# A change to a kernel

A Trainium2 kernel in raw Bass. Each change is traced through the code before it is run; then its result is given, and at the end why.

## The inputs

From the reference program:

~~~python
D_MODEL = 1024
BATCH = 1
SEQ = 512
DEPTH = 1
GLA_HEADS = 4
GLA_QK = D_MODEL // 2
GLA_V = D_MODEL
GLA_DK = GLA_QK // GLA_HEADS
GLA_DV = GLA_V // GLA_HEADS
GLA_LOWRANK = 16
GLA_LOGIT_NORM = 16.0
HGRN_EXPAND = 128
HGRN_HEADS = D_MODEL // HGRN_EXPAND
HGRN_K = D_MODEL
HGRN_V = D_MODEL
HGRN_DV = HGRN_V // HGRN_HEADS
D_FF = ((8 * D_MODEL // 3 + 255) // 256) * 256
CONV_W = 3
CHUNK = 64
EPS = 1e-6
IN_SIZES = (GLA_QK, GLA_QK, GLA_V, GLA_V, GLA_LOWRANK,
            HGRN_K, HGRN_K, HGRN_V, HGRN_V, D_MODEL, D_MODEL)
D_IN = sum(IN_SIZES)
kernel_name = "hybrid_gla_hgrn2_convffn_adaln"
_drawn_inputs = setup_inputs
def setup_inputs(seed: int = 0) -> dict:
    key = jax.random.key(seed)
    ks = jax.random.split(key, 20)
    def nrm(k, shape, scale):
        return jax.random.normal(k, shape, jnp.float32) * scale
    return {
        "x": nrm(ks[0], (BATCH, SEQ, D_MODEL), 1.0),
        "c": nrm(ks[1], (BATCH, D_MODEL), 1.0),
        "w_ada": nrm(ks[2], (DEPTH, D_MODEL, 6 * D_MODEL), 0.5 * D_MODEL ** -0.5),
        "b_ada": nrm(ks[3], (DEPTH, 6 * D_MODEL), 0.02),
        "norm_mix_w": 1.0 + nrm(ks[4], (DEPTH, D_MODEL), 0.02),
        "w_in": nrm(ks[5], (DEPTH, D_MODEL, D_IN), D_MODEL ** -0.5),
        "w_gk2": nrm(ks[6], (DEPTH, GLA_LOWRANK, GLA_QK), GLA_LOWRANK ** -0.5),
        "b_gk2": nrm(ks[7], (DEPTH, GLA_QK), 0.1),
        "gla_norm_w": 1.0 + nrm(ks[8], (DEPTH, GLA_DV), 0.02),
        "hgrn_lb": nrm(ks[9], (DEPTH + 1, HGRN_K), 0.1),
        "hgrn_norm_w": 1.0 + nrm(ks[10], (DEPTH, HGRN_DV), 0.02),
        "w_out": nrm(ks[11], (DEPTH, D_MODEL, D_MODEL), D_MODEL ** -0.5),
        "norm_ffn_w": 1.0 + nrm(ks[12], (DEPTH, D_MODEL), 0.02),
        "w_up": nrm(ks[13], (DEPTH, D_MODEL, 2 * D_FF), D_MODEL ** -0.5),
        "conv_w": nrm(ks[14], (DEPTH, CONV_W, 2 * D_FF), CONV_W ** -0.5),
        "conv_b": nrm(ks[15], (DEPTH, 2 * D_FF), 0.02),
        "w_down": nrm(ks[16], (DEPTH, D_FF, D_MODEL), D_FF ** -0.5),
        "final_norm_w": 1.0 + nrm(ks[17], (D_MODEL,), 0.02),
    }
def setup_inputs(seed=0):
    import zlib
    import numpy as np
    out = dict(_drawn_inputs(seed))
    spreads = {}
    factors = {'b_ada': 2.736,
     'norm_mix_w': 8.0,
     'w_gk2': 2.728,
     'b_gk2': 8.0,
     'gla_norm_w': 27.145,
     'hgrn_lb': 8.0,
     'hgrn_norm_w': 22.985,
     'norm_ffn_w': 22.748,
     'conv_b': 21.99,
     'final_norm_w': 8.503}
    for name, (base, spread) in spreads.items():
        noise = np.random.default_rng([zlib.crc32(name.encode()), seed]).standard_normal(out[name].shape)
        drawn = base * np.exp(spread * noise) if base else spread * noise
        out[name] = __import__('jax').numpy.asarray(drawn.astype(out[name].dtype))
    for name, factor in factors.items():
        out[name] = (out[name] * factor).astype(out[name].dtype)
    return out
~~~

## The kernel

This version passes the check below. Parts that the changes do not touch are left out, as marked.

~~~python
from contextlib import ExitStack
import concourse.bass as bass
from concourse import mybir
F32 = mybir.dt.float32
F32R = mybir.dt.float32r
BF16 = mybir.dt.bfloat16
U32 = mybir.dt.uint32
ALU = mybir.AluOpType
ACT = mybir.ActivationFunctionType
P = 128
D = 1024
T = 512
KT = D // P
# ... lines 14 to 28 left out
HF, HI, HG, MA, MB = (HQ + i * D for i in range(1, 6))
# ... lines 30 to 32 left out
UNITS_FIRST = VALUES + [(GQ, P), (GK, P)] + REST
UNITS = [(GQ, P), (GK, P)] + VALUES + REST
NU = len(UNITS)
U_MIX = 0
# ... lines 37 to 40 left out
RING, RAW = 6, 3
# ... lines 42 to 45 left out
B_PROJ, B_MISC, B_STATE, B_O = 0, 2, 4, 6
V_BANKS = (0, 1, 4, 5)
OUT_BANKS = (0, 1, 4, 5)
TAKE_AFTER = (1, 3)
MISC_Z = 2
MISC_T = (2, 2, 3)
MISC_S = (3, 3, 2)
O_B = (6, 7, 2, 3)
GROUP_STATES = 3 * (TT - 1)
CARRIED = (TT - 1) * P
EARLY, EARLIER = 3 * P, 2 * P
# ... lines 57 to 65 stand in the diff
def raw_slot(u):
    return (u - AHEAD) % RAW
def raw_count(u):
    return (u - AHEAD) // RAW + 1
def act_count(n):
    return n + 1 if n < S_HQ else n - 1
def dve_count(n):
    return n - S_A + 1
def freed(n, first):
    m = n - RING
    if first and m < 4:
# ... lines 77 to 91 left out
def build(nc, x, c, w_ada, b_ada, norm_mix_w, w_in, w_gk2, b_gk2, gla_norm_w, hgrn_lb, hgrn_norm_w,
          w_out, norm_ffn_w, w_up, conv_w, conv_b, w_down, final_norm_w, out):
    ctx = ExitStack()
    with ctx:
        def sem(name):
            return ctx.enter_context(nc.semaphore(name))
# ... lines 98 to 103 left out
        w_hi = sb("w_hi", [P, RING, KT, P], F32R)
        w_lo = sb("w_lo", [P, RING, KT, P], F32R)
        h_hi = sb("h_hi", [P, KT, T], F32R)
        h_lo = sb("h_lo", [P, KT, T], F32R)
        vecs = sb("vecs", [P, 3 * P])
        ada = sb("ada", [P, 48])
        ident = sb("ident", [P, P])
        ones = sb("ones", [P, P])
        cols = sb("cols", [P, 64])
        eps_c, one_c = cols[:, 0:1], cols[:, 1:2]
        c_act = cols[:, 2:10]
        a_mix = cols[:, 10:18]
        lb, omlb = cols[:, 18:26], cols[:, 26:34]
        a_ffn = cols[:, 34:42]
# ... lines 118 to 123 stand in the diff
        lrT = sb("lrT", [P, T])
        gk2 = sb("gk2", [P, T])
        gk2_g = sb("gk2_g", [P, P])
        scan_mask = sb("scan_mask", [P, T], BF16)
        causal = sb("causal", [P, P])
        init = ExitStack()
        si = sbuf(init)
        xT = si("xT", [P, KT, T])
        rows = si("rows", [P, 3, P])
        c_row = si("c_row", [KT, P])
        c_rep = si("c_rep", [P, KT, 32])
        w_lr = si("w_lr", [P, KT, 32])
        x_tok = si("x_tok", [P, TT, D])
        w_first = si("w_first", [P, KT, 4, P])
        xs = si("xs", [P, 2, T])
        ada_w0 = si("ada_w0", [P, 2, KT, 2, 2 * P])
        ada_row = si("ada_row", [P, P])
# ... lines 141 to 145 left out
        ada_w = sm("ada_w", [P, 2, D])
        ada_acc = sm("ada_acc", [P, D])
# ... lines 148 to 177 left out
        hres_tok = sf("hres_tok", [P, TT, D])
# ... lines 179 to 181 left out
        fw_b = sf("fw_b", [P, D])
        p0_hi = sf("p0_hi", [P, T], F32R)
        p0_lo = sf("p0_lo", [P, T], F32R)
        gf_b = sf("gf_b", [P, D])
        gf_dram = nc.dram_tensor("gf_dram", [D], F32, kind="Internal").ap()
        xT_dram = nc.dram_tensor("xT_saved_dram", [P, KT, T], F32, kind="Internal").ap()
        ps = ctx.enter_context(nc.psum_tensor("ps", [P, 8, T], F32))
# ... lines 189 to 191 left out
        w_first_in = [sem(f"w_first_in{i}") for i in range(PIECES)]
# ... lines 193 to 196 left out
        ada0_in = [sem(f"ada0_in{i}") for i in range(PIECES)]
# ... lines 198 to 202 left out
        const_made = sem("const_made")
# ... lines 204 to 216 left out
        xs_made = sem("xs_made")
        w_lr_zero = sem("w_lr_zero")
        gk2_zero = sem("gk2_zero")
        lr_done = sem("lr_done")
        lr_taken = sem("lr_taken")
        ada0_summed = sem("ada0_summed")
        ada0_row_made = sem("ada0_row_made")
        ada0_turned = sem("ada0_turned")
        ada0_made = sem("ada0_made")
        stack_made = sem("stack_made")
# ... lines 227 to 232 stand in the diff
        lo_made = sem("lo_made")
        proj_done = sem("proj_done")
        taken_act = sem("taken_act")
        taken_dve = sem("taken_dve")
        ada_used = sem("ada_used")
        ada_made = sem("ada_made")
        gk2_made = sem("gk2_made")
        z_done = sem("z_done")
        z_made = sem("z_made")
        soft_step = sem("soft_step")
# ... lines 243 to 303 left out
        win_v, wout_v, wup_v, wada_v = map(unit_view, (w_in, w_out, w_up, w_ada))
# ... lines 305 to 312 left out
            if w == 0:
                return ps[:, B_STATE + t // 2, (t % 2) * 2 * P:(t % 2 + 1) * 2 * P]
            return ps[:, B_STATE + w - 1, t * P:(t + 1) * P]
        def by_chunk(ap, odd):
            return ap.rearrange("p (t c i) -> p t c i", c=2, i=CHUNK)[:, :, odd]
        def one_per_tile(h, odd, t0):
            d = decay[:, h].rearrange("p (t c) -> p t c", c=2)
            return d[:, t0:t0 + TT - 1, odd:odd + 1].to_broadcast([P, TT - 1, CHUNK])
        block = ctx.enter_context(nc.Block())
        @block.sync
# ... lines 323 to 331 stand in the diff
            for i in range(PIECES):
                if i >= 2:
# ... lines 334 to 343 stand in the diff
                    sp.wait_ge(lo_made, free)
                sp.dma_start(raw[:, raw_slot(u)], src).then_inc(raw_in[raw_slot(u)], 16)
            def ada_loads(g, ms):
                for m in ms:
                    if isinstance(g, int) and m == 0:
                        sp.wait_ge(proj_done, 1)
                    elif not (isinstance(g, int) and m < 2):
                        sp.wait_ge(ada_used, g * 8 + m - 1)
                    sp.dma_start(ada_w[:, m % 2], wada_v[:, m, bass.ds(g * D + 2 * D, D)]
                                 ).then_inc(ada_in[m % 2], 16)
            def group_loads(g, first):
                for n in range(NU):
                    c0, step = (UNITS_FIRST if first else UNITS)[n]
                    u = U_MIX + n
                    ada_loads(g, (ADA_LOADS_FIRST if first else ADA_LOADS).get(n, ()))
                    if first and n == S_A:
                        sp.dma_start(gnw_b[:], gla_norm_w.to_broadcast([P, 2 * P])).then_inc(nw_in, 16)
                        sp.dma_start(hnw_b[:], hgrn_norm_w.to_broadcast([P, P])).then_inc(nw_in, 16)
                    if not (first and n < AHEAD):
                        load(u, win_v[:, :, bass.ds(g * step + c0, P)],
                             None if first and n < AHEAD + RAW else g * NU + u - RAW + 1)
                    if first and n == AHEAD + 1:
                        sp.wait_ge(xT_made_act, 2)
                        sp.wait_ge(xT_made_dve, X_DVE)
                        sp.dma_start(xT_dram, xT[:]).then_inc(xT_out, 16)
# ... lines 369 to 371 left out
            with sp.Fori(1, GROUPS) as g:
                group_loads(g, False)
            for j in range(KT):
                load(U_OUT + j, wout_v[:, :, j * P:(j + 1) * P], U_OUT + j - RAW + 1)
                if j == 2:
                    sp.wait_ge(o_done, 3 * GROUPS)
                    sp.wait_ge(rn_made, 2 * GROUPS)
                    sp.dma_start(hres[:], xT_dram).then_inc(xT_back, 16)
                if j == 5:
                    sp.wait_ge(m_lo_made, M_LO[-1])
                    sp.dma_start(fw_b[:], final_norm_w.rearrange("(a d) -> a d", a=1).to_broadcast([P, D])
                                 ).then_inc(fw_in, 16)
            with sp.Fori(0, 7) as r:
# ... lines 385 to 391 left out
            with sp.Fori(0, 3) as r:
# ... lines 393 to 398 left out
            for t in range(TT - 1):
                sp.wait_ge(fin_made, t + 1)
                sp.dma_start(out[0, t * P:(t + 1) * P, :].rearrange("p (a b) -> p a b", b=T), prod[:, 4 + 2 * t:6 + 2 * t]).then_inc(out_done, 16)
            for half, made in ((1, fin_last_dve), (0, fin_last_act)):
                sp.wait_ge(made, 1)
                d = slice(half * T, (half + 1) * T)
                sp.dma_start(out[0, (TT - 1) * P:T, d], prod[:, 4 + 2 * (TT - 1) + half]).then_inc(out_done, 16)
            sp.wait_ge(out_done, 16 * (TT + 1))
        @block.gpsimd
        def _(pool):
            pool.memset(ones[:], 1.0).then_inc(const_made, 1)
            pool.memset(ident[:], 0.0).then_inc(const_made, 1)
            pool.wait_ge(const_made, 2)
            pool.affine_select(out=ident[:], in_=ident[:], compare_op=ALU.not_equal, fill=1.0, base=0,
                               pattern=[[-1, P]], channel_multiplier=1).then_inc(const_made, 1)
# ... lines 414 to 416 left out
            row(V_BADA, b_ada[0].rearrange("(r p) -> r p", p=P), 48)
            row(V_NMIX, norm_mix_w[0].rearrange("(r p) -> r p", p=P), 8)
# ... lines 419 to 428 left out
            pool.dma_start(w_lr[:, :, 0:LOWRANK], win_v[:, :, GLR:GLR + LOWRANK]).then_inc(w_lr_in, 16)
# ... lines 430 to 459 left out
            def both(g, t):
                pool.wait_ge(y_made, g * 3 * TT + TT + 2 * t + 2)
                pool.tensor_tensor(gate[:, t], gate[:, t], gate[:, TT + t], ALU.add).then_inc(summed, 1)
# ... lines 463 to 481 left out
            pool.dma_start(gf_dram.rearrange("(k p) -> p k", p=P), ada[:, 40:48],
# ... lines 483 to 485 left out
            pool.dma_start(gf_b[:], gf_dram.rearrange("(a d) -> a d", a=1).to_broadcast([P, D])).then_inc(gf_in, 16)
# ... lines 487 to 496 left out
        def _(act):
            def split_hi(u, count, free):
# ... lines 499 to 501 left out
                act.activation(w_hi[:, slot(u)].rearrange("p k c -> p (k c)"),
                               raw[:, raw_slot(u)].rearrange("p k c -> p (k c)"), ACT.Copy).then_inc(hi_made, 1)
            def split_hi_g(g, n):
                u = U_MIX + n
                first = isinstance(g, int) and g == 0
                split_hi(u, (g * (NU // RAW) + raw_count(u)) * 16,
                         None if first and n < RING else g * NU + freed(n, first))
            act.wait_ge(cols_made, 3)
            act.activation(cols[:, 62:63], one_c, ACT.Sigmoid).then_inc(start_act, 1)
            act.wait_ge(c_turned, 1)
            act.activation(c_act, ps[:, 1, 0:KT], ACT.Sigmoid).then_inc(start_act, 1)
            act.activation(cols[:, 61:62], one_c, ACT.Sqrt).then_inc(start_act, 1)
            def ada0_take(i):
                act.wait_ge(ada0_summed, i + 1)
# ... lines 516 to 524 stand in the diff
            def last_turn_taken(half):
                act.wait_ge(x_turned, 2 * TT - 1 + half)
                act.activation(xT[:, 4 * half:4 * half + 4, (TT - 1) * P:], ps[:, 4 + half].rearrange("p (k c) -> p k c", c=P),
                               ACT.Copy).then_inc(xT_made_act, 1)
            for t in range(TT):
                act.wait_ge(x_in[t], 16)
                if t:
                    act.wait_ge(start_act, t + 3)
                act.activation(xs[:].rearrange("p a b -> p (a b)"), x_tok[:, t], ACT.Square,
                               accum_out=ssq[:, t:t + 1]).then_inc(start_act, 1)
                if t == 0:
                    ada0_take(0)
                if t == 2:
                    roots(0, 2, 3)
            last_turn_taken(0)
            roots(2, 4, 5)
            act.wait_ge(vecs_made, 1)
            act.activation(vecs[:, P:3 * P], ps[:, 0, P:3 * P], ACT.Copy).then_inc(vecs_made, 1)
            first_hi(0)
            for k in range(KT):
                act.wait_ge(xs_made, k + 1)
                act.activation(h_hi[:, k], xs[:, k % 2], ACT.Identity, bias=ada[:, k:k + 1]).then_inc(h_hi_made, 1)
                if k == 0:
# ... lines 548 to 554 stand in the diff
            act.wait_ge(start_dve, 8)
            act.activation(lbt[:, 1:3].rearrange("p a k -> p (a k)"), lbt[:, 1:3].rearrange("p a k -> p (a k)"),
                           ACT.Exp).then_inc(start_act, 1)
            act.wait_ge(lr_done, 1)
            act.activation(lrT[:, :], ps[:, B_MISC], ACT.Copy).then_inc(lr_taken, 1)
            def exps(g, h, inv):
                s = h % 2
                act.wait_ge(d_made, g * 6 + 2 * h + 2)
                if h == 2:
                    act.wait_ge(o_done, g * 3 + 1)
                else:
# ... lines 566 to 578 left out
            def take_kT(g, h):
                act.wait_ge(turned, g * 3 + h + 1)
                act.wait_ge(u_done, g * 3 + (1 if h == 2 else 0))
                act.activation(kT[:, h % 2, 0:TT - 1].rearrange("p t c -> p (t c)"), ps[:, MISC_T[h], 0:CARRIED], ACT.Copy
# ... lines 583 to 591 left out
            def hgrn_rms(g):
# ... lines 593 to 600 left out
                act.activation(cols[:, 62:63], one_c, ACT.Sigmoid)
# ... lines 602 to 607 left out
            def take_merged(g):
                act.wait_ge(xT_out, 16)
                act.wait_ge(mt_done, g * TT + TT)
                for i in range(2):
                    act.activation(merged[:, bass.ds(g * 2 + i, 1), :].rearrange("p a t -> p (a t)"),
                                   ps[:, B_STATE + i], ACT.Copy).then_inc(merged_made, 1)
            def merged_hi(ks, tok, n):
                act.wait_ge(merged_made, 6)
                act.wait_ge(proj_done, U_OUT - NU + n + 1)
                act.activation(h_hi[:, ks, tok], merged[:, ks, tok], ACT.Copy).then_inc(m_hi_made, 1)
            def group(g, first, last):
                v0 = 0 if first else 2
                q0 = 4 if first else 0
                for n in range(NU):
# ... lines 622 to 651 left out
                    bank = ps[:, V_BANKS[n] if first and n < 4 else B_PROJ + (U_MIX + n) % 2]
                    if v0 <= n < v0 + 4:
                        act.activation(v[:, n - v0], bank, ACT.Copy).then_inc(taken_act, 1)
                    elif n == q0:
                        act.wait_ge(qq_made, g * 6)
                        act.activation(qry[:, 1], bank, ACT.Copy).then_inc(taken_act, 1)
                    elif n == q0 + 1:
                        act.wait_ge(kk_made, g * 6)
                        act.activation(key[:, 1], bank, ACT.Copy).then_inc(taken_act, 1)
                    elif n in (6, 7):
# ... lines 662 to 667 left out
                        act.activation(lg[:, i], bank, ACT.Sigmoid).then_inc(sig_made, 1)
                        act.activation(key[:, i], bank, ACT.Sigmoid, scale=-1.0).then_inc(taken_act, 1)
                    elif S_HQ <= n < S_B:
                        act.wait_ge(qq_made, g * 6 + 2)
                        act.activation(qry[:, n - S_HQ], bank, ACT.Sigmoid).then_inc(sig_made, 1)
                    else:
# ... lines 674 to 678 left out
                        act.activation(sg[:, j % 2], bank, ACT.Sigmoid).then_inc(taken_act, 1)
# ... lines 680 to 689 left out
            for k in (6, 7):
                act.activation(h_hi[:, k], ps[:, B_STATE + k - 6], ACT.Copy).then_inc(m_hi_made, 1)
            split_hi(U_OUT + 4, 16 * raw_count(U_OUT + 4), U_OUT)
            split_hi(U_OUT + 5, 16 * raw_count(U_OUT + 5), U_OUT)
            act.activation(cols[:, 62:63], one_c, ACT.Ln).then_inc(start_act, 1)
            for j in range(KT):
# ... lines 696 to 700 left out
                act.activation(prod[:, KT + j], hres[:, j], ACT.Copy, scale=a_ffn[:, j:j + 1]).then_inc(ha_made, 1)
# ... lines 702 to 704 left out
            act.activation(rn2[:], ps[:, B_MISC], ACT.Ln, bias=eps_c, scale=1.0 / D).then_inc(rn2_step, 1)
            act.wait_ge(rn2_step, 1)
            act.activation(rn2[:], rn2[:], ACT.Exp, scale=-0.5).then_inc(rn2_step, 1)
            for k in range(KT):
                act.wait_ge(n_made, k + 1)
                act.activation(h_hi[:, k], n_tmp[:, k % 2], ACT.Identity, bias=ada[:, 24 + k:25 + k]
# ... lines 711 to 713 left out
            def conv_unit(r, m):
# ... lines 715 to 719 left out
                act.activation(conv[:, m], ps[:, m], ACT.Identity, bias=vecs[:, bass.ds(ch + V_CONVB, 1)],
                               scale=vecs[:, bass.ds(ch + V_TAP2, 1)]).then_inc(conv_a, 1)
# ... lines 722 to 734 left out
            def prod_hi(r, f, free, dst=None):
                act.wait_ge(prod_made, r * 6 + f + 1)
                act.wait_ge(proj_done, free)
                act.activation(dst if dst is not None else h_hi[:, f % 6], prod[:, bass.ds(r * 6 + f, 1), :].rearrange("p a t -> p (a t)"),
                               ACT.Copy).then_inc(p_hi_made, 1)
            act.wait_ge(prod_made, 19)
            for m in range(2):
# ... lines 742 to 747 left out
                act.activation(conv[:, m], ps[:, m], ACT.Identity, bias=vecs[:, V_CONVB + ch:V_CONVB + ch + 1],
                               scale=vecs[:, V_TAP2 + ch:V_TAP2 + ch + 1]).then_inc(conv_a, 1)
# ... lines 750 to 758 left out
            act.activation(cols[:, 62:63], one_c, ACT.Sqrt).then_inc(start_act, 1)
            for t in range(TT):
# ... lines 761 to 765 left out
                act.activation(frs[:, t:t + 1], frs[:, t:t + 1], ACT.Sqrt, scale=float(D)).then_inc(fsq_made, 1)
                act.wait_ge(fsq_made, 3 * t + 3)
                if t < TT - 1:
                    act.wait_ge(fin_weighed, 2 * t + 2)
                    weighed = prod[:, 4 + 2 * t:6 + 2 * t].rearrange("p a b -> p (a b)")
                    act.activation(weighed, weighed, ACT.Copy, scale=frs[:, t:t + 1]
                                   ).then_inc(fin_made, 1)
                else:
                    act.wait_ge(fin_weighed, 2 * t + 1)
                    act.activation(prod[:, 4 + 2 * t], prod[:, 4 + 2 * t], ACT.Copy, scale=frs[:, t:t + 1]
                                   ).then_inc(fin_last_act, 1)
        @block.vector
        def _(dve):
            def split_lo(u, count):
                dve.wait_ge(hi_made, count)
                dve.tensor_tensor(w_lo[:, slot(u)].rearrange("p k c -> p (k c)"),
                                  raw[:, raw_slot(u)].rearrange("p k c -> p (k c)"),
                                  w_hi[:, slot(u)].rearrange("p k c -> p (k c)").bitcast(F32),
                                  ALU.subtract).then_inc(lo_made, 1)
            dve.memset(rows[:], 0.0).then_inc(rows_zero, 1)
            dve.memset(cols[:, 0:1], EPS).then_inc(cols_made, 1)
            dve.memset(cols[:, 1:2], 1.0).then_inc(cols_made, 1)
            dve.memset(qscale, float(SCALE2) ** 0.5).then_inc(cols_made, 1)
            dve.wait_ge(start_act, 2)
            dve.tensor_tensor(c_act, ps[:, 1, 0:KT], c_act, ALU.mult).then_inc(start_dve, 1)
# ... lines 791 to 806 stand in the diff
                if k >= 2:
                    dve.wait_ge(h_full_made, k - 1)
                    dve.wait_ge(h_lo_made, k - 1)
                dve.scalar_tensor_tensor(out=xs[:, k % 2], in0=xT[:, k], scalar=a_mix[:, k:k + 1], in1=ps[:, 6],
                                         op0=ALU.mult, op1=ALU.mult).then_inc(xs_made, 1)
            def h_rest(k):
                dve.wait_ge(h_hi_made, k + 1)
                dve.scalar_tensor_tensor(out=h_lo[:, k], in0=xs[:, k % 2], scalar=ada[:, k:k + 1],
# ... lines 815 to 824 stand in the diff
                                ps[:, 2 + (2 * t + half) % 4].rearrange("p (k c) -> p k c", c=P)
                                ).then_inc(xT_made_dve, 1)
            def inverses(a, b, count):
                dve.wait_ge(start_act, count)
                dve.tensor_scalar(rst[:, a:b], ssq[:, a:b], 1.0 / D, EPS, ALU.mult, ALU.add).then_inc(start_dve, 1)
                dve.wait_ge(start_dve, 2 + a)
                dve.reciprocal(rst[:, a:b], rst[:, a:b]).then_inc(start_dve, 1)
            def diagonals(a, b, count):
                dve.wait_ge(start_act, count)
# ... lines 834 to 839 stand in the diff
            inverses(0, 2, 5)
            for half in range(2):
                turn_taken(2, half)
            dve.wait_ge(vecs_turned, 3)
            dve.tensor_copy(vecs[:, 0:P], ps[:, 0, 0:P]).then_inc(vecs_made, 1)
            diagonals(0, 2, 7)
            inverses(2, 4, 8)
            dve.wait_ge(vecs_made, 1)
            diagonals(2, 4, 9)
            ada0_finish(0)
# ... lines 850 to 865 stand in the diff
            dve.wait_ge(start_dve, 6)
            dve.tensor_tensor(lbt[:, 1], l0, lbt[:, 0], ALU.subtract).then_inc(start_dve, 1)
            dve.tensor_tensor(lbt[:, 2], l1, lbt[:, 0], ALU.subtract).then_inc(start_dve, 1)
            split_lo(U_MIX + AHEAD, U_MIX + AHEAD + 1)
            dve.wait_ge(start_act, 10)
            dve.tensor_tensor(lbt[:, 3], lbt[:, 1], lbt[:, 2], ALU.add).then_inc(start_dve, 1)
            dve.wait_ge(start_dve, 9)
            dve.reciprocal(lbt[:, 4], lbt[:, 3]).then_inc(start_dve, 1)
            dve.wait_ge(start_dve, 10)
            dve.tensor_tensor(lb, lbt[:, 1], lbt[:, 4], ALU.mult).then_inc(start_dve, 1)
            dve.wait_ge(start_dve, 11)
            dve.tensor_scalar(omlb, lb, -1.0, 1.0, ALU.mult, ALU.add).then_inc(start_dve, 1)
            dve.wait_ge(gk2_in, 4 * 16)
            def decays(g, h, b):
# ... lines 880 to 884 left out
                dve.tensor_tensor_scan(bcum[:, b], scan_mask[:], src, 0.0, ALU.mult, ALU.add).then_inc(scan_made, 1)
                dve.wait_ge(scan_made, g * 3 + h + 1)
                for dst, at in ((d_last, CHUNK - 1), (d_ref, CHUNK // 2 - 1)):
                    dve.tensor_tensor(dst[:, b].rearrange("p (c t) -> p c t", t=CHUNK), b3,
                                      b3[:, :, at:at + 1].to_broadcast([P, NCH, CHUNK]),
                                      ALU.subtract).then_inc(d_made, 1)
# ... lines 891 to 915 left out
            def mask_scores(g, h):
# ... lines 917 to 919 left out
                dve.memset(cols[:, 63:64], 0.0)
                dve.copy_predicated(sT[:, h % 2], causal[:].bitcast(U32).unsqueeze(1).to_broadcast([P, TT, P]),
                                    ps[:, MISC_S[h]].rearrange("p (t i) -> p t i", i=P)).then_inc(sT_made, 1)
            def states(g, w):
# ... lines 924 to 926 left out
                for t in range(TT - 1):
# ... lines 928 to 930 left out
                    else:
                        dve.wait_ge(state_made, g * GROUP_STATES + (TT - 1) * w + t)
                        ins = dve.scalar_tensor_tensor(out=state[:, t, side], in0=state[:, t - 1, side],
                                                       scalar=decay2[:, w, t:t + 1], in1=u_of(w, t),
                                                       op0=ALU.mult, op1=ALU.add)
# ... lines 936 to 940 left out
            def weigh(g, n):
                dve.wait_ge(taken_act, g * N_ACT + act_count(n))
                bank = ps[:, B_PROJ + (U_MIX + n) % 2, 0:2 * P]
                if n < S_HQ:
                    dve.wait_ge(mt_done, g * TT)
                    ins = dve.tensor_tensor(gate[:, n - S_A], bank, gnw_b[:], ALU.mult)
                else:
                    dve.wait_ge(summed, g * TT)
                    ins = dve.tensor_tensor(gate[:, TT + n - S_B].rearrange("p (a b) -> p a b", b=P),
                                            bank.rearrange("p (a b) -> p a b", b=P),
                                            hnw_b[:].unsqueeze(1).to_broadcast([P, 2, P]), ALU.mult)
# ... lines 952 to 958 left out
            def hgrn_y(g, t):
                dve.wait_ge(rn_made, g * 2 + 2)
                dve.wait_ge(gated, g * 2 * TT + TT + t + 1)
                for w in range(2):
                    i = TT * (w + 1) + t
                    part = gate[:, TT + t, w * P:(w + 1) * P]
                    dve.scalar_tensor_tensor(out=part, in0=ps[:, O_B[t], w * P:(w + 1) * P], scalar=rn[:, i:i + 1],
                                             in1=part, op0=ALU.mult, op1=ALU.mult).then_inc(y_made, 1)
            def ada_rows(g, m):
# ... lines 968 to 971 left out
                else:
                    dve.wait_ge(ada_used, g * KT + m)
                    ins = dve.scalar_tensor_tensor(out=ada_acc[:], in0=ada_w[:, m % 2], scalar=c_act[:, m:m + 1],
                                                   in1=ada_acc[:], op0=ALU.mult, op1=ALU.add)
                ins.then_inc(ada_used, 1)
                if m == KT - 1:
                    dve.wait_ge(ada_used, g * KT + KT)
                    dve.tensor_reduce(ada_t[:, bass.ds(g, 1)].rearrange("p a b -> p (a b)"),
                                      ada_acc[:].rearrange("p (b j) -> p b j", j=32),
                                      mybir.AxisListType.X, ALU.add, apply_transpose=True).then_inc(ada_folded, 1)
            def gla_z(g):
                dve.wait_ge(z_done, g + 1)
                dve.tensor_scalar(lg[:, 0], ps[:, MISC_Z], vecs[:, bass.ds(g + V_BGK, 1)], None, ALU.add
                                  ).then_inc(z_made, 1)
            def gla_decays(g):
                dve.wait_ge(soft_step, g * 3 + 3)
                dve.scalar_tensor_tensor(out=lg[:, 0], in0=lg[:, 0], scalar=0.0, in1=lg[:, 1],
                                         op0=ALU.min, op1=ALU.subtract).then_inc(la_made, 1)
                dve.wait_ge(la_made, g + 1)
                decays(g, 0, 0)
            def merged_lo(ks, tok, count):
                dve.wait_ge(m_hi_made, count)
                dve.tensor_tensor(h_lo[:, ks, tok], merged[:, ks, tok], h_hi[:, ks, tok].bitcast(F32), ALU.subtract
                                  ).then_inc(m_lo_made, 1)
            def group(g, first, last):
# ... lines 997 to 1001 left out
                for n in range(NU):
# ... lines 1003 to 1017 left out
                    if first and n == 7:
                        dve.wait_ge(nw_in, 32)
                        dve.tensor_reduce(stack[:], ident[:].rearrange("p (b j) -> p j b", j=32),
                                          mybir.AxisListType.X, ALU.add).then_inc(stack_made, 1)
# ... lines 1022 to 1062 left out
            for k in (6, 7):
                dve.wait_ge(m_hi_made, k - 1)
                dve.tensor_tensor(h_lo[:, k], ps[:, B_STATE + k - 6], h_hi[:, k].bitcast(F32), ALU.subtract
                                  ).then_inc(m_lo_made, 1)
            dve.wait_ge(ada_summed, 1)
            dve.tensor_tensor(ada[:, 16:48], ps[:, B_O, 0:32], vecs[:, V_BADA + 16:V_BADA + 48], ALU.add
# ... lines 1069 to 1072 left out
            dve.scalar_tensor_tensor(out=a_ffn, in0=ada[:, 32:40], scalar=1.0, in1=vecs[:, V_NFFN:V_NFFN + 8],
                                     op0=ALU.add, op1=ALU.mult).then_inc(a_ffn_made, 1)
# ... lines 1075 to 1079 left out
            def squares_sum(j):
# ... lines 1081 to 1083 left out
                dve.tensor_tensor(rn2[:], rn2[:], n_tmp[:, (j - 1) % 2], ALU.add).then_inc(sq2_summed, 1)
            for j in range(KT):
# ... lines 1086 to 1088 left out
                dve.scalar_tensor_tensor(out=hres[:, j], in0=ps[:, OUT_BANKS[j % 4]],
                                         scalar=ada[:, 16 + j:17 + j], in1=hres[:, j],
                                         op0=ALU.mult, op1=ALU.add).then_inc(hres_made, 1)
# ... lines 1092 to 1104 left out
            for k in range(KT):
# ... lines 1106 to 1108 left out
                dve.scalar_tensor_tensor(out=h_lo[:, k], in0=n_tmp[:, k % 2], scalar=ada[:, 24 + k:25 + k],
                                         in1=h_hi[:, k].bitcast(F32), op0=ALU.add, op1=ALU.subtract
# ... lines 1111 to 1115 left out
            def taps(r, m, b, end):
                ch = r * 3 + (m // 2) + (m % 2) * FT if end is None else end + (m % 2) * FT
                dve.wait_ge(conv_a, r * 6 + b + 1)
                dve.scalar_tensor_tensor(out=conv[:, m, 1:T], in0=ps[:, m, 0:T - 1],
                                         scalar=vecs[:, bass.ds(ch + V_TAP1, 1)], in1=conv[:, m, 1:T],
                                         op0=ALU.mult, op1=ALU.add).then_inc(conv_b_, 1)
                dve.wait_ge(conv_b_, r * 6 + b + 1)
                dve.scalar_tensor_tensor(out=conv[:, m, 2:T], in0=ps[:, m, 0:T - 2],
                                         scalar=vecs[:, bass.ds(ch + V_TAP0, 1)], in1=conv[:, m, 2:T],
                                         op0=ALU.mult, op1=ALU.add).then_inc(conv_made, 1)
# ... lines 1126 to 1134 left out
            def prod_lo(r, f, lo=None, hi=None):
# ... lines 1136 to 1138 left out
                dve.tensor_tensor(lo, prod[:, bass.ds(r * 6 + f, 1), :].rearrange("p a t -> p (a t)"),
                                  hi.bitcast(F32), ALU.subtract).then_inc(p_lo_made, 1)
# ... lines 1141 to 1156 left out
            for t in range(TT):
                for half in range(2):
# ... lines 1159 to 1164 left out
                    dve.tensor_tensor(hres_tok[:, t, d], hres_tok[:, t, d], y, ALU.add).then_inc(fin_step, 1)
# ... lines 1166 to 1169 left out
                dve.tensor_scalar(frs[:, t:t + 1], fss[:, 2 * t:2 * t + 1], fss[:, 2 * t + 1:2 * t + 2], EPS * D,
                                  ALU.add, ALU.add).then_inc(frs_made, 1)
# ... lines 1172 to 1178 left out
        def _(pe):
            def three(dst, pairs, start=True, stop=True):
                n = len(pairs)
                for i, ((a_hi, a_lo), (b_hi, b_lo)) in enumerate(pairs):
                    pe.matmul(dst, a_hi, b_hi, start=start and i == 0, stop=False)
                    pe.matmul(dst, a_hi, b_lo, start=False, stop=False)
                    last = pe.matmul(dst, a_lo, b_hi, start=False, stop=stop and i == n - 1)
                return last
            def unit(u, bank):
                s = slot(u)
                return three(ps[:, bank], [((w_hi[:, s, k], w_lo[:, s, k]), (h_hi[:, k], h_lo[:, k]))
                                           for k in range(KT)])
            pe.wait_ge(const_made, 3)
            pe.wait_ge(c_in, 16)
            pe.transpose(ps[:, 1, 0:KT], c_row[:], ident[0:KT, 0:KT]).then_inc(c_turned, 1)
            def keep_busy(n):
# ... lines 1195 to 1212 stand in the diff
                    if t >= 2:
                        pe.wait_ge(xT_made_dve, 2 * (t - 2) + half + 1)
                    for k in range(4):
                        j = 4 * half + k
                        last = pe.transpose(ps[:, 2 + (2 * t + half) % 4, k * P:(k + 1) * P],
                                            x_tok[:, t, j * P:(j + 1) * P], ident[:])
                    last.then_inc(x_turned, 1)
            def roots_spread(a, b):
                pe.wait_ge(rdiag_made, b)
                for t in range(a, b):
                    last = pe.matmul(ps[:, 6, t * P:(t + 1) * P], ones[:], h_full[:, 7, t * P:(t + 1) * P],
                                     start=True, stop=True)
                return last
            def low_rank_part(half):
                for k in range(4 * half, 4 * half + 4):
                    pe.wait_ge(h_full_made, k + 1)
# ... lines 1229 to 1235 stand in the diff
                x_turn(t)
            pe.wait_ge(rows_in, 16 * 8)
            for i in range(3):
                pe.transpose(ps[:, 0, i * P:(i + 1) * P], rows[:, i], ident[:]).then_inc(vecs_turned, 1)
            ada0_turn(0)
            x_turn(TT - 1)
            keep_busy(3)
            roots_spread(0, 2)
            roots_spread(2, 4).then_inc(rb_done, 1)
            keep_busy(4)
            def values(t, k, part, w):
                return pe.matmul(ps[:, V_BANKS[t]].rearrange("p (a b) -> p a b", b=P), part[:, k, t * P:(t + 1) * P],
                                 w[:, 0:4, k], start=k == 0 and part is h_hi and w is w_hi,
                                 stop=k == KT - 1 and part is h_lo)
            pe.wait_ge(vecs_made, 2)
# ... lines 1251 to 1257 stand in the diff
                        pe.wait_ge(xT_made_act, 2)
# ... lines 1259 to 1267 stand in the diff
                    low_rank_part(1).then_inc(lr_done, 1)
                pe.wait_ge(h_lo_made, k + 1)
                for t in range(TT):
                    last = values(t, k, h_lo, w_hi)
                    if k == KT - 1:
                        last.then_inc(proj_done, 1)
                if k in SUMS_AFTER:
                    ada0_sums(SUMS_AFTER[k])
            def turn(g, h):
                pe.wait_ge(kk_made, g * 6 + 2 * h + 1)
                for t in range(TT - 1):
                    last = pe.transpose(ps[:, MISC_T[h], t * P:(t + 1) * P], kp[:, h % 2, t * P:(t + 1) * P], ident[:])
# ... lines 1280 to 1323 left out
            def merged_turn(g, t0=0, t1=TT):
                pe.wait_ge(state_made, (g + 1) * GROUP_STATES)
                for t in range(t0, t1):
                    pe.wait_ge(summed, g * TT + t + 1)
                    for i in range(2):
                        last = pe.transpose(ps[:, B_STATE + i, t * P:(t + 1) * P], gate[:, t, i * P:(i + 1) * P], ident[:])
# ... lines 1330 to 1336 left out
            def group(g, first):
                quads = (S_A, S_B) if first else (2, S_A, S_B)
                for n in range(NU):
# ... lines 1340 to 1345 left out
                    if not quad:
                        pe.wait_ge(lo_made, g * NU + u + 1)
                    elif n == quad[0]:
                        pe.wait_ge(lo_made, g * NU + u + 4)
# ... lines 1350 to 1353 left out
                    bank = B_PROJ + u % 2
                    if quad:
                        tok = slice((n - quad[0]) * P, (n - quad[0] + 1) * P)
                        last = three(ps[:, bank].rearrange("p (a b) -> p a b", b=P),
                                     [((h_hi[:, k, tok], h_lo[:, k, tok]), (w_hi[:, 2:6, k], w_lo[:, 2:6, k]))
                                      for k in range(KT)])
                    else:
                        last = unit(u, bank)
# ... lines 1362 to 1389 left out
            def interleaved(u0, banks, ready_hi, counts_hi, ready, counts, between, free):
                pe.wait_ge(lo_made, u0 + len(banks))
                for k in range(KT):
# ... lines 1393 to 1395 left out
                    for i, bank in enumerate(banks):
# ... lines 1397 to 1399 left out
                        pe.matmul(ps[:, bank], w_hi[:, s, k], h_hi[:, k], start=k == 0, stop=False)
                        pe.matmul(ps[:, bank], w_lo[:, s, k], h_hi[:, k], start=False, stop=False)
                    pe.wait_ge(ready, counts[k])
                    for i, bank in enumerate(banks):
                        last = pe.matmul(ps[:, bank], w_hi[:, slot(u0 + i), k], h_lo[:, k], start=False, stop=k == KT - 1)
# ... lines 1405 to 1421 left out
            for j in range(2, KT):
                pe.wait_ge(lo_made, U_OUT + j + 1)
# ... lines 1424 to 1428 left out
            for part in range(2):
                if part:
# ... lines 1431 to 1433 left out
                last = three(ps[:, OUT_BANKS[(KT - 1) % 4]],
                             [((w_hi[:, sl, k], w_lo[:, sl, k]), (h_hi[:, k], h_lo[:, k]))
                              for k in range(4 * part, 4 * part + 4)], start=part == 0, stop=part == 1)
            last.then_inc(proj_done, 1)
            def token_major(t):
# ... lines 1439 to 1444 left out
                for k in range(KT):
                    last = pe.transpose(ps[:, B_O - 2 * (t % 2) + k // 4, (k % 4) * P:(k % 4 + 1) * P],
                                        hres[:, k, t * P:(t + 1) * P], ident[:])
# ... lines 1448 to 1452 left out
            def up_unit(r, m, b):
                pe.wait_ge(lo_made, r * 6 + U_UP + b + 1)
# ... lines 1455 to 1467 left out
            def down(a_hi, a_lo, u, t, half, start=False, stop=False):
# ... lines 1469 to 1471 left out
                return three(ps[:, 2 * t + half].rearrange("p (a b) -> p a b", b=P),
                             [((a_hi[:, tok], a_lo[:, tok]),
                               (w_hi[:, s, cols_], w_lo[:, s, cols_]))], start=start, stop=stop)
            pe.wait_ge(ht_made, TT)
            pe.wait_ge(lo_made, U_DOWN + 1)
# ... lines 1477 to 1484 left out
            def down_unit(r, m):
                pe.wait_ge(lo_made, r * 6 + U_DOWN + m + 1)
# ... lines 1487 to 1496 left out
            pe.wait_ge(lo_made, U_END)
# ... lines 1498 to 1505 left out
def kernel(**inputs):
# ... lines 1507 to 1515 left out
    out = nc.dram_tensor("out_dram", (1, T, D), F32, kind="ExternalOutput").ap()
# ... lines 1517 to 1519 left out
~~~

## The check

Each version is built for the chip and then run in the instruction-level simulator with its race detector on. The run must end, and the outputs must be finite and agree with the reference within bounds. A version can fail by a data race, a semaphore race, a deadlock, NaN or inf, wrong values, a read of memory that it has not written, or a refusal by the build. The simulator fills memory that was never written with NaN and refuses most reads of bytes that still belong to an earlier tile.

## Change 1, to the kernel above

~~~diff
--- before.py
+++ after.py
@@ -57,9 +57,11 @@
 M_LO = (3, 3, 4, 4, 4, 4, 5, 6)
 V_BADA, V_NMIX, V_NFFN, V_CONVB, V_LB, V_BGK = 0, 48, 56, 64, 108, 124
 V_TAP0, V_TAP1, V_TAP2 = 128, 172, 256
-PIECES = KT // 2
-SUMS_AFTER = {0: 1, 2: 2, 4: 3}
-TURN_IN = {1: 1, 3: 2, 5: 3}
+PIECE = ((0, 1), (1, 2), (3, 2), (5, 2), (7, 1))
+PIECES = len(PIECE)
+PIECE_OF = (0, 1, 1, 2, 2, 3, 3, 4)
+SUMS_AFTER = {1: 2, 3: 3, 4: 4}
+TURN_IN = {2: 2, 4: 3, 5: 4}
 X_DVE = 2 * (TT - 1)
 def slot(u):
     return u % RING
@@ -118,6 +120,7 @@
         ssq, rst = cols[:, 45:49], cols[:, 49:53]
         decay2 = cols[:, 42:54].rearrange("p (h t) -> p h t", t=TT)
         qscale = cols[:, 58:59]
+        pick = cols[:, 42:44]
         frs = cols[:, 54:58]
         fss = sb("fss", [P, 2 * TT])
         lbt = sb("lbt", [P, 5, KT])
@@ -227,6 +230,9 @@
         ada_folded = sem("ada_folded")
         ada_summed = sem("ada_summed")
         h_full_made = sem("h_full_made")
+        late_hi_made = sem("late_hi_made")
+        late_lo_made = sem("late_lo_made")
+        pick_made = sem("pick_made")
         h_hi_made = sem("h_hi_made")
         h_lo_made = sem("h_lo_made")
         hi_made = sem("hi_made")
@@ -323,9 +329,10 @@
         def _(sp):
             sp.dma_start(c_row[:], c[0].rearrange("(r p) -> r p", p=P)).then_inc(c_in, 16)
             def ada0_loads(i):
+                k0, nb = PIECE[i]
                 for a in range(2):
-                    c0 = a * D + 2 * i * P
-                    sp.dma_start(ada_w0[:, i % 2, :, a], wada_v[:, :, c0:c0 + 2 * P]).then_inc(ada0_in[i], 16)
+                    c0 = a * D + k0 * P
+                    sp.dma_start(ada_w0[:, i % 2, :, a, 0:nb * P], wada_v[:, :, c0:c0 + nb * P]).then_inc(ada0_in[i], 16)
             ada0_loads(0)
             for t in range(TT):
                 sp.dma_start(x_tok[:, t], x[0, t * P:(t + 1) * P, :]).then_inc(x_in[t], 16)
@@ -334,10 +341,11 @@
                     sp.wait_ge(ada0_summed, i - 1)
                 if i:
                     ada0_loads(i)
+                k0, nb = PIECE[i]
                 for a in range(2):
                     c0 = VALUES[2 * a][0]
-                    sp.dma_start(w_first[:, 2 * i:2 * i + 2, 2 * a:2 * a + 2],
-                                 win_v[:, 2 * i:2 * i + 2, c0:c0 + 2 * P].rearrange("p k (u c) -> p k u c", c=P)
+                    sp.dma_start(w_first[:, k0:k0 + nb, 2 * a:2 * a + 2],
+                                 win_v[:, k0:k0 + nb, c0:c0 + 2 * P].rearrange("p k (u c) -> p k u c", c=P)
                                  ).then_inc(w_first_in[i], 16)
             def load(u, src, free):
                 if free is not None:
@@ -516,9 +524,10 @@
                 act.wait_ge(ada0_turned, i)
                 act.activation(ada_row[:], ps[:, 7, 0:P], ACT.Copy).then_inc(ada0_row_made, 1)
             def first_hi(i):
+                k0, nb = PIECE[i]
                 act.wait_ge(w_first_in[i], 32)
-                act.activation(w_hi[:, 0:4, 2 * i:2 * i + 2].rearrange("p u k c -> p k u c"),
-                               w_first[:, 2 * i:2 * i + 2], ACT.Copy).then_inc(hi_made, 1)
+                act.activation(w_hi[:, 0:4, k0:k0 + nb].rearrange("p u k c -> p k u c"),
+                               w_first[:, k0:k0 + nb], ACT.Copy).then_inc(hi_made if i < 4 else late_hi_made, 1)
             def roots(a, b, count):
                 act.wait_ge(start_dve, count)
                 act.activation(rst[:, a:b], rst[:, a:b], ACT.Sqrt).then_inc(start_act, 1)
@@ -548,7 +557,7 @@
                     last_turn_taken(1)
                 act.activation(h_full[:, k], xs[:, k % 2], ACT.Identity, bias=ada[:, k:k + 1]
                                ).then_inc(h_full_made, 1)
-                if k in (1, 3, 5):
+                if k in (0, 2, 4, 6):
                     ada0_take(k // 2 + 1)
                     first_hi(k // 2 + 1)
             split_hi(U_MIX + AHEAD, 16 * raw_count(U_MIX + AHEAD), None)
@@ -791,16 +800,20 @@
             dve.wait_ge(start_dve, 1)
             dve.tensor_copy(c_rep[:], c_act.unsqueeze(2).to_broadcast([P, KT, 32])).then_inc(c_rep_made, 1)
             def ada0_finish(i):
-                k0 = 2 * i
+                k0, nb = PIECE[i]
                 def part(ap):
-                    return ap.rearrange("p (a b) -> p a b", b=KT)[:, :, k0:k0 + 2]
+                    return ap.rearrange("p (a b) -> p a b", b=KT)[:, :, k0:k0 + nb]
                 dve.wait_ge(ada0_turned, i + 1)
-                dve.tensor_tensor(part(ada[:, 0:16]),
-                                  ps[:, 3 if i else 1, 0:P].rearrange("p (a b c) -> p a b c", b=2, c=32)[:, :, :, 0],
-                                  part(vecs[:, V_BADA:V_BADA + 16]), ALU.add).then_inc(ada0_made, 1)
+                bank = 3 if i else 1
+                if nb == 1:
+                    sums = ps[:, bank, 0:2].unsqueeze(2)
+                else:
+                    sums = ps[:, bank, 0:P].rearrange("p (a b c) -> p a b c", b=2, c=32)[:, :, :, 0]
+                dve.tensor_tensor(part(ada[:, 0:16]), sums, part(vecs[:, V_BADA:V_BADA + 16]), ALU.add
+                                  ).then_inc(ada0_made, 1)
                 dve.wait_ge(ada0_made, 2 * i + 1)
-                dve.scalar_tensor_tensor(out=a_mix[:, k0:k0 + 2], in0=ada[:, 8 + k0:10 + k0], scalar=1.0,
-                                         in1=vecs[:, V_NMIX + k0:V_NMIX + k0 + 2],
+                dve.scalar_tensor_tensor(out=a_mix[:, k0:k0 + nb], in0=ada[:, 8 + k0:8 + k0 + nb], scalar=1.0,
+                                         in1=vecs[:, V_NMIX + k0:V_NMIX + k0 + nb],
                                          op0=ALU.add, op1=ALU.mult).then_inc(ada0_made, 1)
                 dve.wait_ge(ada0_made, 2 * i + 2)
             def x_scaled(k):
@@ -815,10 +828,15 @@
                                          in1=h_hi[:, k].bitcast(F32), op0=ALU.add, op1=ALU.subtract
                                          ).then_inc(h_lo_made, 1)
             def first_lo(i):
-                dve.wait_ge(hi_made, i + 1)
-                part = w_hi[:, 0:4, 2 * i:2 * i + 2].rearrange("p u k c -> p k u c")
-                dve.tensor_tensor(w_lo[:, 0:4, 2 * i:2 * i + 2].rearrange("p u k c -> p k u c"),
-                                  w_first[:, 2 * i:2 * i + 2], part.bitcast(F32), ALU.subtract).then_inc(lo_made, 1)
+                k0, nb = PIECE[i]
+                if i < 4:
+                    dve.wait_ge(hi_made, i + 1)
+                else:
+                    dve.wait_ge(late_hi_made, 1)
+                part = w_hi[:, 0:4, k0:k0 + nb].rearrange("p u k c -> p k u c")
+                dve.tensor_tensor(w_lo[:, 0:4, k0:k0 + nb].rearrange("p u k c -> p k u c"),
+                                  w_first[:, k0:k0 + nb], part.bitcast(F32), ALU.subtract
+                                  ).then_inc(lo_made if i < 4 else late_lo_made, 1)
             def turn_taken(t, half):
                 dve.wait_ge(x_turned, 2 * t + half + 1)
                 dve.tensor_copy(xT[:, 4 * half:4 * half + 4, t * P:(t + 1) * P],
@@ -834,6 +852,8 @@
                 for t in range(a, b):
                     dve.tensor_scalar(h_full[:, 7, t * P:(t + 1) * P], ident[:], rst[:, t:t + 1], None,
                                       ALU.mult).then_inc(rdiag_made, 1)
+            dve.wait_ge(const_made, 3)
+            dve.tensor_tensor(pick, ident[:, 0:2 * 32:32], ident[:, 2 * 32:P:32], ALU.add).then_inc(pick_made, 1)
             for t in range(2):
                 for half in range(2):
                     turn_taken(t, half)
@@ -850,16 +870,17 @@
             dve.wait_ge(rb_done, 1)
             dve.wait_ge(xT_made_act, 1)
             dve.wait_ge(xT_made_dve, X_DVE)
-            for i in range(PIECES):
+            for i, (k0, nb) in enumerate(PIECE):
                 if i:
                     ada0_finish(i)
                 if i == 2:
                     dve.wait_ge(xT_made_act, 2)
-                x_scaled(2 * i)
+                x_scaled(k0)
                 first_lo(i)
-                h_rest(2 * i)
-                x_scaled(2 * i + 1)
-                h_rest(2 * i + 1)
+                h_rest(k0)
+                if nb == 2:
+                    x_scaled(k0 + 1)
+                    h_rest(k0 + 1)
             dve.wait_ge(vecs_made, 2)
             l0, l1 = vecs[:, V_LB:V_LB + 8], vecs[:, V_LB + 8:V_LB + 16]
             dve.tensor_tensor(lbt[:, 0], l0, l1, ALU.max).then_inc(start_dve, 1)
@@ -1195,18 +1216,25 @@
                 for _ in range(n):
                     pe.matmul(ps[:, 7, 0:P], ident[:], ident[:], start=True, stop=True)
             def ada0_sums(i):
+                nb = PIECE[i][1]
                 pe.wait_ge(ada0_in[i], 32)
                 pe.wait_ge(ada0_row_made, i)
-                for k in range(KT):
+                for k in range(0, KT, 3 - nb):
                     for j in range(4):
-                        last = pe.matmul(ps[32 * j:32 * j + 32, 7, 0:P], c_rep[:, k],
-                                         ada_w0[:, i % 2, k, j // 2, (j % 2) * P:(j % 2 + 1) * P],
-                                         start=k == 0, stop=k == KT - 1)
+                        k_in, a, b = (k + j // 2, j % 2, 0) if nb == 1 else (k, j // 2, j % 2)
+                        last = pe.matmul(ps[32 * j:32 * j + 32, 7, 0:P], c_rep[:, k_in],
+                                         ada_w0[:, i % 2, k_in, a, b * P:(b + 1) * P],
+                                         start=k == 0, stop=k + 3 - nb == KT)
                 last.then_inc(ada0_summed, 1)
             def ada0_turn(i):
                 pe.wait_ge(ada0_row_made, i + 1)
                 pe.wait_ge(ada0_made, 2 * i)
-                pe.transpose(ps[:, 3 if i else 1, 0:P], ada_row[:], ident[:]).then_inc(ada0_turned, 1)
+                bank = 3 if i else 1
+                if PIECE[i][1] == 1:
+                    pe.wait_ge(pick_made, 1)
+                    pe.matmul(ps[:, bank, 0:2], ada_row[:], pick, start=True, stop=True).then_inc(ada0_turned, 1)
+                else:
+                    pe.transpose(ps[:, bank, 0:P], ada_row[:], ident[:]).then_inc(ada0_turned, 1)
             def x_turn(t):
                 pe.wait_ge(x_in[t], 16)
                 for half in range(2):
@@ -1229,7 +1257,7 @@
                     j = 32 * (k % 4)
                     last = pe.matmul(ps[j:j + 32, B_MISC], w_lr[:, k], h_full[:, k], start=half == 0, stop=half == 1)
                 return last
-            keep_busy(12)
+            keep_busy(7)
             pe.wait_ge(c_rep_made, 1)
             ada0_sums(0)
             for t in range(TT - 1):
@@ -1251,7 +1279,11 @@
             pe.wait_ge(xT_made_act, 1)
             pe.wait_ge(xT_made_dve, X_DVE)
             for k in range(KT):
-                pe.wait_ge(hi_made, k // 2 + 1)
+                piece = PIECE_OF[k]
+                if piece < 4:
+                    pe.wait_ge(hi_made, piece + 1)
+                else:
+                    pe.wait_ge(late_hi_made, 1)
                 pe.wait_ge(h_hi_made, k + 1)
                 for t in range(TT):
                     if k == 0 and t == TT - 1:
@@ -1259,9 +1291,16 @@
                     if k in TURN_IN and t == 2:
                         ada0_turn(TURN_IN[k])
                     values(t, k, h_hi, w_hi)
-                pe.wait_ge(lo_made, k // 2 + 1)
+                if k == 0:
+                    ada0_sums(1)
+                if piece < 4:
+                    pe.wait_ge(lo_made, piece + 1)
+                else:
+                    pe.wait_ge(late_lo_made, 1)
                 for t in range(TT):
                     values(t, k, h_hi, w_lo)
+                if k == 0:
+                    ada0_turn(1)
                 if k == KT - 1:
                     pe.wait_ge(w_lr_in, 16)
                     low_rank_part(0)
~~~

### Trace

1. The diff, hunk by hunk.
- Constants: `PIECE`, five pieces of width 1, 2, 2, 2, 1; `PIECE_OF`, `SUMS_AFTER`, `TURN_IN`.
- `pick = cols[:, 42:44]`; new semaphores `late_hi_made`, `late_lo_made`, `pick_made`.
- SP: `ada0_loads` and the `w_first` loads take their widths from `PIECE`.
- ACT: `first_hi` by piece, its last increment on `late_hi_made`; takes at k = 0, 2, 4, 6.
- DVE: `ada0_finish` gets a two-column form, `first_lo` a late form; the `pick` write; the piece loop.
- PE: `ada0_sums` pairs k for width 1; `ada0_turn` uses a matmul with `pick`; `keep_busy(7)`; new waits; `ada0_sums(1)` and `ada0_turn(1)` inside k = 0.

2. Coverage. Pieces cover k = 0; 1,2; 3,4; 5,6; 7. `PIECE_OF` gives 0,1,1,2,2,3,3,4, which agrees. The semaphore lists use `PIECES` = 5, so `w_first_in[4]` and `ada0_in[4]` exist.

3. Does the width-1 sum still add all eight k? The loop is `range(0, KT, 3 - nb)` = 0, 2, 4, 6. Row block j takes `k_in = k + j // 2`, a = `j % 2`. Blocks 0 and 1 hold the even-k sums for a = 0, 1; blocks 2 and 3 hold the odd-k sums for a = 0, 1. Start is at k = 0, stop at k + 2 == 8, so k = 6. For width 2 the step is 1, stop at k = 7, and the operands are the old ones. Columns read are 0:P, exactly what `ada_w0[:, i % 2, :, a, 0:nb * P]` loads.

4. Does `pick` join the right halves? `ident[:, 0:64:32]` is columns 0 and 32; `ident[:, 64:128:32]` is 64 and 96. Column 0 of `pick` is one at partitions 0 and 64, column 1 at 32 and 96. By the Trainium skill's TensorE page, a matmul gives lhsT.T @ rhs, so output (c, 0) is block 0 plus block 2 (a = 0, all k), and (c, 1) is block 1 plus block 3 (a = 1). The 32 rows of each block are equal, because `c_rep` repeats c. `sums` is [P, 2, 1], like `part(ada[:, 0:16])` with k0 = 0 or 7. Values hold.

5. Who writes `pick`, and who else uses those bytes? DVE writes after `const_made` 3, which follows the `affine_select` of `ident`. PE waits `pick_made` 1 at both width-1 turns. Columns 42:44 lie past `a_ffn` (34:42) and before `ssq` (45:49). `decay2` (42:54) overlaps them. The last read is in `ada0_turn(4)`; DVE waits `ada0_turned` 5 in `ada0_finish(4)` before any group work, and the decays depend on that later DVE work. The overlap closes. Operands are fp32 SBUF on DVE and PE, output to PSUM: legal.

6. Piece 0. PE runs `ada0_sums(0)`, ACT takes the row, PE writes bank 1 columns 0:2. Earlier readers of bank 1 are the sigmoid and the `c_act` product; `c_rep_made` follows both. `values` for t = 1 writes bank 1 only after `h_hi_made` 1, which depends on `ada0_finish(0)` having read it.

7. Could k = 0 deadlock? ACT makes `h_hi[0]`, runs `last_turn_taken(1)`, makes `h_full[0]`, then waits `ada0_summed` 2. PE needs `hi_made` 1, `h_hi_made` 1 and `xT_made_act` 2, all issued by ACT earlier, then issues `ada0_sums(1)`. ACT copies the row to `ada0_row_made` 2 and does `first_hi(1)`. PE waits `lo_made` 1, which DVE gives in `first_lo(0)` ahead of `ada0_finish(1)`. Then `ada0_turn(1)` finds row 2 and `ada0_made` 2. DVE's `h_rest(0)` needs only `h_hi_made` 1. The cycle does not form.

8. Middle trips. After k = 1, `ada0_sums(2)` gives `ada0_summed` 3; ACT at k = 2 takes it to row 3; PE at k = 2, t = 2 turns it; DVE finishes piece 2 and releases k = 3. At k = 3 PE needs `hi_made` 3 (ACT after its k = 2) and `lo_made` 3. Then `ada0_sums(3)` gives 4; ACT at k = 4 takes it, and `h_hi[4]` comes before that take. PE at k = 4 turns piece 3 with row 4 and `ada0_made` 6. The `i == 2` wait for `xT_made_act` 2 precedes `x_scaled(4)`, the first use of the upper half of `xT`.

9. Is `TURN_IN[5] = 4` too early? `ada0_turn(4)` at PE k = 5 waits row 5, made by ACT at its k = 6 after `h_hi[6]` and `h_full[6]`. That needs `xs_made` 7. `x_scaled(6)` needs `h_full_made` 5 and `h_lo_made` 5 and follows `h_rest(5)`, which needs `h_hi_made` 6. Piece 3 was turned at PE k = 4, so none of these waits on PE k = 5. `ada0_summed` 5 comes after PE k = 4, and `ada0_made` 8 from `ada0_finish(3)`. ACT runs ahead and the wait is met.

10. The loads. SP at i = 2, 3, 4 waits `ada0_summed` 1, 2, 3. Piece 4 reuses buffer 0 after `ada0_sums(2)`; piece 3 reuses buffer 1 after `ada0_sums(1)`. Sum 3 is issued after PE k = 1, which needs only pieces 0 and 1. No cycle. Each wait for 32 covers both DMAs on a semaphore of its own, the full increments that the skill's DMA page asks for.

11. The last piece. `first_hi(4)` follows ACT's take at k = 6 and needs `w_first_in[4]` 32. DVE waits `late_hi_made` 1, PE waits both late semaphores at k = 7. Four increments of `hi_made` and `lo_made` remain from the first units, so the next unit is still count 5 (`U_MIX + AHEAD + 1`). Could `w_first` or `ada_w0` be overwritten early? `proj_done` 1 is issued by PE at k = 7 after both late waits and every sum, so a writer that waits for it comes after them. The order likely closes.

12. PSUM collisions. The PSUM page calls for guarding by bank and quadrant. Bank 7 is rewritten by `ada0_sums(i)` only after `ada0_row_made` i. Bank 3 last held x tile 2, read before `X_DVE`; each turn then waits `ada0_made` 2i, so DVE has read the previous result. The values banks 0, 1, 4, 5 are disjoint from 3 and 7, so `start=True` there clears nothing of theirs.

13. `keep_busy(7)` only reduces dummy writes to bank 7. `proj_done` still rises by four at k = 7. Readers of `ada0_made` in left-out lines, if any, cannot be judged here.

14. The riskiest new access is the PE read of `pick` and the bank-3 matmul at k = 5; `pick_made` 1, row 5 and `ada0_made` 8 close it, and `ada0_turned` 5 protects the bytes from `decay2`. No fault is found in the printed lines; the forecast is a pass.

Verdict before the run: it passes the check (chance of passing: 88 in 100).

### Result

The version passed the check. It also gave the right result on a Trainium2 chip.

## Why change 1 passed

A near version failed with a data race:

~~~text
RaceCondition: Single-core race (core 0)
WRITE(cols) without proper synchronization with prior op WRITE(cols) which is Activation instruction #3, but this WRITE is only synchronized with Activation instructions through #2.
Prior Instruction I-871 : ACT Activation out=[dt.float32@cols_set+61:[[64, 128], [1, 1]]] in=[dt.float32@cols_set+1:[[64, 128], [1, 1]], 0, 1, 0] func=ActivationFunctionType.Sqrt  update:S[start_act]++1
Current Instruction I-2172 : DVE TensorTensor wait:S[const_made]>=3 out=[dt.float32@cols_set+60:[[64, 128], [1, 2]]] in=[dt.float32@ident_set:[[128, 128], [32, 2]], dt.float32@ident_set+64:[[128, 128], [32, 2]]] op=AluOpType.add  update:S[pick_made]++1
~~~

From that version to this one:

~~~diff
--- before.py
+++ after.py
@@ -121,5 +121,5 @@
         decay2 = cols[:, 42:54].rearrange("p (h t) -> p h t", t=TT)
         qscale = cols[:, 58:59]
-        pick = cols[:, 60:62]
+        pick = cols[:, 42:44]
         frs = cols[:, 54:58]
         fss = sb("fss", [P, 2 * TT])
~~~

The place most easily broken is the new `pick`, two columns carved out of the shared tensor `cols`. DVE writes it with no wait on ACT beyond the earlier `dve.wait_ge(start_act, 2)`; the new `dve.wait_ge(const_made, 3)` orders it only after Pool's `ident`.

`pick = cols[:, 42:44]` keeps it right. `a_ffn` ends at column 42, `ssq` begins at 45, and no printed line touches 42 or 43 before the reads. `decay2` covers them later. Before that, `ada0_finish(4)` waits for `ada0_turned` 5, so PE's last read is complete before later DVE work. The `decay2` write itself is left out.

The near version used `cols[:, 60:62]`. Column 61 is the target of `act.activation(cols[:, 61:62], one_c, ACT.Sqrt)`, the third ACT instruction. The message names exactly that pair: I-871 writes `cols_set+61`, I-2172 writes two columns from `cols_set+60`, and DVE is synchronized only through #2. A late Sqrt would put 1.0 in every partition of the second `pick` column, so the matmul would sum all 128 rows of `ada_row` in its second output column, instead of one row each of blocks 1 and 3; that value error was not run.

The deciding rule comes from the message: two engines' writes to the same bytes need an ordering. The columns come from the code.

The split sum holds too: even k in blocks 0 and 1, odd k in 2 and 3, joined by ones at partitions 0, 64 and 32, 96.

The trace in hindsight. The forecast was right. Step 5 decided it: it named the writer of `pick`, the neighbours 34:42 and 45:49, and `ada0_turned` 5 ahead of the `decay2` reuse. Recounted: turns at k = 2, 4, 5 wait for rows 3, 4, 5; SP waits for `ada0_summed` 1, 2, 3; x tile 2 was the last in bank 3.

Step 5 rests on left-out lines for the `decay2` writer, step 11 on the unprinted value of `AHEAD` for count 5, and step 13 leaves unseen readers of `ada0_made` open. The pass settles these in the simulator, and the chip run gave the right result.

To carry over. When a change places a new small operand in a shared scratch tensor, list every alias and every throwaway write to those columns on each engine, table warm-ups such as `cols[:, 61:62]` included, and find the wait that orders each against the new write and its last read.
